# A change to a kernel

A Trainium2 kernel in raw Bass. Each change is traced through the code before it is run; then its result is given, and at the end why.

## The inputs

From the reference program:

~~~python
D_MODEL = 1024
BATCH = 1
SEQ = 256
DEPTH = 2
DEC_BATCH = 1
DEC_SEQ = 512
PAST_LEN = 128
GRID_W = 64
N_MIXERS = 2
N_RET_LAYERS = (DEPTH + 1) // 2
N_NA_LAYERS = DEPTH // 2
RET_HEADS = 4
RET_QK_DIM = D_MODEL // RET_HEADS
RET_V_DIM = 2 * D_MODEL // RET_HEADS
RET_CHUNK = 128
ROPE_THETA = 10000.0
NA_HEADS = 16
NA_HEAD_DIM = D_MODEL // NA_HEADS
NA_MAX_ROWS = 8
NA_WIN_COLS = 16
NA_Q_COLS = 16
NA_BAND_COLS = 32
N_EXPERTS = 16
EC_CAPACITY = 2
D_FF_EXPERT = D_MODEL
PLE_DIM = 256
NORM_EPS = 1e-6
kernel_name = "hybrid_retention_natten_ec_encoder"
F32 = jnp.float32
_drawn_inputs = setup_inputs
def setup_inputs(seed: int = 0) -> dict:
    key = jax.random.key(seed)
    ks = jax.random.split(key, 24)
    def nrm(k, shape, scale):
        return jax.random.normal(k, shape, F32) * scale
    def gain(k, shape):
        return 1.0 + 0.05 * jax.random.normal(k, shape, F32)
    D = D_MODEL
    base_logit = jnp.asarray(np.log(2.0 ** (5 + np.arange(RET_HEADS)) - 1.0), F32)
    return {
        "x_prompt": nrm(ks[0], (BATCH, SEQ, D), 1.0),
        "x_sample": nrm(ks[1], (DEC_BATCH, DEC_SEQ, D), 1.0),
        "p_prompt": nrm(ks[2], (DEPTH, BATCH, SEQ, PLE_DIM), 1.0),
        "p_sample": nrm(ks[3], (DEPTH, DEC_BATCH, DEC_SEQ, PLE_DIM), 1.0),
        "ret_w_in": nrm(ks[4], (N_RET_LAYERS, D, 6 * D), D ** -0.5),
        "ret_decay_logit": base_logit[None, None, :] + nrm(ks[5], (N_RET_LAYERS, 2, RET_HEADS), 0.1),
        "ret_gn_w": gain(ks[6], (N_RET_LAYERS, 2 * D)),
        "ret_w_out": nrm(ks[7], (N_RET_LAYERS, 2 * D, D), (2 * D) ** -0.5),
        "na_w_in": nrm(ks[8], (N_NA_LAYERS, D, 3 * D), D ** -0.5),
        "na_rpb": nrm(ks[9], (N_NA_LAYERS, NA_HEADS, 2 * NA_MAX_ROWS - 1, 2 * NA_WIN_COLS - 1), 0.1),
        "na_w_out": nrm(ks[10], (N_NA_LAYERS, D, D), D ** -0.5),
        "mix_norm": gain(ks[11], (DEPTH, D)),
        "ffn_norm": gain(ks[12], (DEPTH, D)),
        "ple_norm": gain(ks[13], (DEPTH, D)),
        "router_w": nrm(ks[14], (DEPTH, D, N_EXPERTS), D ** -0.5),
        "exp_w_gate": nrm(ks[15], (DEPTH, N_EXPERTS, D, D_FF_EXPERT), D ** -0.5),
        "exp_w_up": nrm(ks[16], (DEPTH, N_EXPERTS, D, D_FF_EXPERT), D ** -0.5),
        "exp_w_down": nrm(ks[17], (DEPTH, N_EXPERTS, D_FF_EXPERT, D), D_FF_EXPERT ** -0.5),
        "ple_w_up": nrm(ks[18], (DEPTH, PLE_DIM, D), PLE_DIM ** -0.5),
        "ple_w_gate": nrm(ks[19], (DEPTH, D, D), D ** -0.5),
        "final_norm": gain(ks[20], (D,)),
    }
def setup_inputs(seed=0):
    import zlib
    import numpy as np
    out = dict(_drawn_inputs(seed))
    spreads = {}
    factors = {'na_rpb': 3.38, 'ple_norm': 3.877}
    for name, (base, spread) in spreads.items():
        noise = np.random.default_rng([zlib.crc32(name.encode()), seed]).standard_normal(out[name].shape)
        drawn = base * np.exp(spread * noise) if base else spread * noise
        out[name] = __import__('jax').numpy.asarray(drawn.astype(out[name].dtype))
    for name, factor in factors.items():
        out[name] = (out[name] * factor).astype(out[name].dtype)
    return out
~~~

## The kernel

This version passes the check below. Parts that the changes do not touch are left out, as marked.

~~~python
from contextlib import ExitStack
import numpy as np
import concourse.bass as bass
from concourse import mybir
ALU = mybir.AluOpType
ACT = mybir.ActivationFunctionType
AX_X = mybir.AxisListType.X
F32 = mybir.dt.float32
F32R = mybir.dt.float32r
BF16 = mybir.dt.bfloat16
U32 = mybir.dt.uint32
P = 128
D = 1024
DT = D // P
SEQ_P, SEQ_S = 256, 512
TOK = SEQ_P + SEQ_S
TT = TOK // P
GROUPS = [(0, SEQ_P), (SEQ_P, SEQ_S)]
HALF = 512
EPS = 1e-6
RET_HEADS, RET_DK, RET_DV = 4, 256, 512
STRIP = SEQ_S + SEQ_S - P
STRIP0 = SEQ_S - P
# ... lines 24 to 29 stand in the diff
RPB_A, RPB_B = 15, 31
RPB_PAD = 64
WIDE_S, WIDE_P = 3 * COLS_S, 3 * COLS_P
A_P = 2 * ROWS_P - 1
A0_P = RPB_A // 2 - (ROWS_P - 1)
EXPERTS = 16
CAP_P, CAP_S = 2 * SEQ_P // EXPERTS, 2 * SEQ_S // EXPERTS
CAP = CAP_P + CAP_S
# ... lines 38 to 40 left out
NA_KEYS = [(0, 2, 0), (0, 2, 256), (2, 2, 512), (2, 3, 768), (3, 3, 768), (4, 2, 1152)]
MASK_W = 1408
def at(base, per, i):
    return base + i * per if per else base
# ... lines 45 to 48 left out
    def add(self, phase, keys, passes=1):
        places = [place for _, place in keys]
        local = {}
        for key, place in keys:
            local[place] = local.get(place, 0) + 1
            per = places.count(place) if passes > 1 else 0
            self.where[phase, key] = (place, self.count[place] + local[place], per)
        for place, n in local.items():
            self.count[place] += n * passes
    def get(self, phase, key, i):
        place, first, per = self.where[phase, key]
        return place, first, per, at(first, per, i)
class Chain:
    def __init__(self, eng, sem):
        self.eng, self.sem, self.base, self.local, self.i, self.per = eng, sem, 0, 0, 0, 0
# ... lines 64 to 67 left out
    def enter(self, i, per):
        self.base += self.local
        self.local, self.i, self.per = 0, i, per
    def leave(self, passes):
        assert self.local == self.per, (self.local, self.per)
        self.base += self.per * passes
        self.local, self.i, self.per = 0, 0, 0
def psum_keys(keys):
    return [(k, n % 8) for n, k in enumerate(keys)]
def ret_keys():
    keys = []
    for g, (_, n) in enumerate(GROUPS):
# ... lines 80 to 82 left out
        for t in range(nt + 1):
            if t < nt:
                keys.append(("o", g, t))
            if t:
                keys.append(("tr", g, t - 1))
        keys += [("out", g, t, f) for f in range(2) for t in range(nt)]
# ... lines 89 to 115 stand in the diff
          exp_w_down, ple_w_up, ple_w_gate, final_norm, rope_cos, rope_sin, row_minus_col, col_mask,
          y_prompt, y_sample):
    ctx = ExitStack()
    with ctx:
        def sb(name, shape, dt=F32):
            return ctx.enter_context(nc.sbuf_tensor(name, shape, dt))
        def sem(name):
            return ctx.enter_context(nc.semaphore(name))
        rows_normed = [nc.dram_tensor(f"rows_normed{l}", [TOK, D], F32, kind="Internal").ap() for l in range(2)]
        rows_summed = [nc.dram_tensor(f"rows_summed{l}", [TOK, D], F32, kind="Internal").ap() for l in range(2)]
        bias_s = nc.dram_tensor("bias_s", [COLS_S, NA_HEADS, RPB_A, WIDE_S], F32, kind="Internal").ap()
        bias_p = nc.dram_tensor("bias_p", [COLS_P, NA_HEADS, A_P, WIDE_P], F32, kind="Internal").ap()
# ... lines 128 to 134 left out
        d_parts = put("d_parts", [P, 2, 2, 2048], 16, F32R)
        xt = [put(f"xt{k}", [P, DT, TOK], 96 + 24 * k, F32R) for k in range(2)]
# ... lines 137 to 140 left out
        bias = put("bias", [P, QUAD, 8 * WIDE_S + 4 * WIDE_P], 176)
# ... lines 142 to 169 left out
        n_qk = put("n_qk", [P, 4, TOK], 48)
        n_v = put("n_v", [P, TT, 256], 60)
        n_ot = put("n_ot", [P, DT, TOK], 66)
        n_s = put("n_s", [P, 2, 3 * P], 90)
        n_p = put("n_p", [P, 2, 3 * P], 168)
        n_pt = put("n_pt", [P, 2, 3 * P], 171)
        n_o = put("n_o", [P, 2, 256], 174)
# ... lines 177 to 200 left out
        bank = [ctx.enter_context(nc.psum_tensor(f"bank{b}", [P, HALF], F32)) for b in range(8)]
        psum, slot = Plan(8), Plan(6)
# ... lines 203 to 213 left out
        psum.add("norm0", norm_uses)
        psum.add("ret", psum_keys(ret_keys()), RET_HEADS)
        psum.add("norm1", norm_uses)
        plan_moe(0)
# ... lines 218 to 224 stand in the diff
        psum.add("norm5", norm_uses)
        plan_ple(1)
        for l in range(2):
            slot.add(f"moe{l}", [(s, s) for s in range(6)], EXPERTS)
        chunks = {"ret": [], "ple": [], "na": [], "naout": []}
        for g, (_, n) in enumerate(GROUPS):
            nt = n // P
# ... lines 232 to 250 stand in the diff
        bank_free = [sem(f"bank_free{b}") for b in range(8)]
        slot_full = [sem(f"slot_full{s}") for s in range(6)]
        raw_full = [sem(f"raw_full{b}") for b in range(2)]
        part_h, part_l = sem("part_h"), sem("part_l")
        part_used = sem("part_used")
# ... lines 256 to 258 left out
        na_tl = sem("na_tl")
# ... lines 260 to 283 left out
        moe_y_free = [sem(f"moe_y_free{l}") for l in range(2)]
        resid_saved = [sem(f"resid_saved{l}") for l in range(2)]
# ... lines 286 to 292 stand in the diff
                pe.wait_ge(bank_free[b], at(first - 1, per, i))
            return bank[b], bank_full[b]
        def filled(eng, phase, key, i=0):
            b, _, _, n = psum.get(phase, key, i)
            eng.wait_ge(bank_full[b], n)
            return bank[b], bank_free[b]
        def matmuls_done(eng, phase, key, i=0):
            b, _, _, n = psum.get(phase, key, i)
            eng.wait_ge(bank_full[b], n)
        def drained(eng, phase, key, i=0):
            b, _, _, n = psum.get(phase, key, i)
            eng.wait_ge(bank_free[b], n)
        def split_done(eng, l, s, e):
            eng.wait_ge(moe_wl[l], at(2 * s + 2, 12, e))
        def parts_free(eng, l, c, phase, e):
            c = c - 3
            if c % 2 == 0:
                eng.wait_ge(moe_wused[l], at(c // 2 + 1, 6, e))
            else:
# ... lines 312 to 317 stand in the diff
        def part_free(eng, phase, end_phase, c, i=0, kind=None, before=0):
            end = chunks[kind or phase][c][1]
            if end is None:
                _, first, per, _ = goes_on.get(phase, c, 0)
                eng.wait_ge(part_used, at(first - before * per, per, i))
            else:
                b, first, per, _ = psum.get(end_phase, end, 0)
                eng.wait_ge(bank_full[b], at(first - before * per, per, i))
        def high_of_chunk(act, phase, c, i=0, dst=None, n=2048, src=None):
            k = max(k for (ph, (cc, k)) in raw_loads.where if ph == phase and cc == c)
            b, first, per, _ = raw_loads.get(phase, (c, k), 0)
# ... lines 329 to 335 stand in the diff
        def natural_rows(src_p, src_s, tiles):
            return [(src_p.rearrange("(t p) d -> p t d", p=P), tiles[:, 0:2, :]),
                    (src_s.rearrange("(t p) d -> p t d", p=P), tiles[:, 2:TT, :])]
        def grid_rows(src_p, src_s, tiles):
# ... lines 340 to 356 left out
        def _(sp):
            sp.dma_start(resid[:, 0:2, :], x_prompt[0].rearrange("(t p) d -> p t d", p=P)).then_inc(x_in[0], 16)
            sp.dma_start(resid[:, 2:TT, :], x_sample[0].rearrange("(t p) d -> p t d", p=P)).then_inc(x_in[1], 16)
# ... lines 360 to 366 stand in the diff
                    sp.dma_start(dst[:, :, k * n:(k + 1) * n], src).then_inc(raw_full[b], 16)
            def ret_chunk(c, h):
                w = ret_w_in[0]
                k, half = c % 8 // 2, c % 2
# ... lines 371 to 405 left out
            def ple_loads(l, order):
                w = ple_w_gate[l]
                srcs = [block_of(ple_w_up[l], 0, 2, 0, D)] + [block_of(w, 4 * k, 4, f * HALF, HALF)
# ... lines 409 to 412 left out
                sp.wait_ge(moe_added[l], 16 * EXPERTS)
                rows = grid_rows if order else natural_rows
                src = rows_summed[l]
                for g, (dram, tiles) in row_pairs(rows(src[0:SEQ_P, :], src[SEQ_P:TOK, :], resid)):
                    sp.dma_start(tiles, dram).then_inc(resid_in[l][g], 16)
                split_done(sp, l, 5, EXPERTS - 1)
                for g, (dram, tiles) in row_pairs(rows(p_prompt[l, 0], p_sample[l, 0], e_p)):
                    sp.dma_start(tiles, dram).then_inc(p_in[l], 16)
                for c in range(2, 5):
                    raw_free(sp, f"ple{l}", c - 2)
                    chunk(f"ple{l}", c, srcs[c])
# ... lines 424 to 452 stand in the diff
        def _(pool):
            chain = Chain(pool, pool_step)
# ... lines 455 to 490 left out
            def mixture(l, order):
# ... lines 492 to 501 left out
                def scatter(phase, e, n):
# ... lines 503 to 508 left out
                    pool.wait_ge(moe_added[l], at(16, 16, n))
# ... lines 510 to 514 left out
                with pool.Fori(0, EXPERTS - 2) as e:
                    chain.enter(e, 2)
                    matmuls_done(pool, f"moe{l}", "x1", e)
                    gather(e + 2)
                    scatter(f"moe{l}", e, e)
# ... lines 520 to 532 stand in the diff
            with pool.Fori(0, RET_HEADS) as h:
                chain.enter(h, TT)
                for t in range(TT):
                    pool.wait_ge(ret_var, at(t + 1, TT, h))
                    hold(pool)
                    rsqrt(mv[:, t % 2, 1:2], 1.0, mvr[:, t % 2:t % 2 + 1], t).then_inc(ret_rstd, 1)
                chain.leave(RET_HEADS)
            norm(1, 0, 0)
# ... lines 541 to 551 stand in the diff
            outs = [y_prompt[0, 0:P], y_prompt[0, P:SEQ_P]] + [y_sample[0, t * P:(t + 1) * P] for t in range(4)]
            for t in range(TT):
                pool.wait_ge(norm_sq[6], t + 1)
                rsqrt(sumsq[:, t:t + 1], 1.0 / D, rstd[:, t:t + 1], t).then_inc(norm_rs[6], 1)
# ... lines 556 to 560 left out
        def _(act):
# ... lines 562 to 672 left out
            def embedding(l):
# ... lines 674 to 677 left out
                for f in range(2):
# ... lines 679 to 681 left out
                    for t in range(TT):
                        if f or t >= 2:
                            u = TT * f + t - 2
                            drained(act, f"ple{l}", ("u", u % TT, u // TT))
                        b, done = filled(act, f"ple{l}", ("g", t, f))
                        nc.scalar.activation(e_sig[:, t % 2, :], b[:, :], ACT.Sigmoid).then_inc(done, 1)
                    if f == 0:
                        part_free(act, f"ple{l}", f"ple{l}", 2, kind="ple")
                        high_of_chunk(act, f"ple{l}", 4)
            norm(1, 0)
            mixture(0)
            embedding_weights(0)
# ... lines 694 to 744 stand in the diff
            embedding_weights(1)
            norm(5)
# ... lines 747 to 749 left out
        def _(pe):
            def transposes(phase, key, srcs, i=0, w=P):
                b, full = fill(pe, phase, key, i)
                for c, src in enumerate(srcs):
                    k = src.shape[0]
                    last = nc.tensor.transpose(b[:, c * w:(c + 1) * w], src, ident[0:k, 0:k])
                last.then_inc(full, 1)
            def product(phase, key, lhs, rhs, i=0, m=P):
                b, full = fill(pe, phase, key, i)
# ... lines 759 to 770 left out
            def part_products(parts, x, phase, keys, tiles, weights_stay, first, last, i=0, done=None, m=P):
                for n, key in enumerate(keys):
                    if first:
                        b, full = fill(pe, phase, key, i)
                    else:
                        b, full = bank[psum.get(phase, key, i)[0]], bank_full[psum.get(phase, key, i)[0]]
                    for j in range(tiles):
                        for wk, xk in ((0, 0), (1, 0), (0, 1)):
                            w = parts[wk][:, j, :]
                            y = x(xk, n, j)
                            lhs, rhs = (parts[wk][:, j, weights_stay(n)], y) if weights_stay else (y, w)
                            ins = nc.tensor.matmul(b[0:m, 0:rhs.shape[-1]], lhs, rhs,
                                                   start=(first and j == 0 and wk == xk == 0),
                                                   stop=(last and j == tiles - 1 and xk == 1))
                    if last:
                        ins.then_inc(full, 1)
                if not last and done is not None:
# ... lines 788 to 794 stand in the diff
                for g, (first, n) in enumerate(GROUPS):
                    nt = n // P
                    def two_chunks(c, keys, x, weights_stay=None):
# ... lines 798 to 804 left out
                    pe.wait_ge(ret_rot, at(2 * g + 2, 4, h))
# ... lines 806 to 886 left out
            def embedding(l):
# ... lines 888 to 891 left out
                for f in range(2):
                    keys = [("g", t, f) for t in range(TT)]
                    part_products(chunk_parts(f"ple{l}", 1 + 2 * f), lambda k, t, j: xt[k][:, j, t * P:(t + 1) * P],
                                  f"ple{l}", keys, 4, None, True, False, done=part_used)
                    parts = chunk_parts(f"ple{l}", 2 + 2 * f)
                    for t in range(TT):
                        part_products(parts, lambda k, n, j: xt[k][:, 4 + j, t * P:(t + 1) * P],
                                      f"ple{l}", keys[t:t + 1], 4, None, False, True)
                        if f == 0:
                            drained(pe, f"ple{l}", ("pt", t))
# ... lines 902 to 905 left out
            mixture(0)
            norm(2)
# ... lines 908 to 970 stand in the diff
            embedding(1)
        @block.vector
        def _(dve):
# ... lines 974 to 1165 left out
            def embedding(l):
# ... lines 1167 to 1172 left out
                for f in range(2):
                    low_of_chunk(dve, f"ple{l}", 3 + f)
                    for t in range(TT):
# ... lines 1176 to 1181 left out
                        drained(dve, f"ple{l}", ("u", t, f))
                        r = resid[:, t, f * HALF:(f + 1) * HALF]
                        v.tensor_tensor(r, r, e_prod[:, t % 2, :], ALU.add).then_inc(ple_add[l], 1)
# ... lines 1185 to 1187 left out
            norm(2)
            embedding(0)
            for c in range(2):
# ... lines 1191 to 1241 stand in the diff
                v.tensor_tensor(xt[1][:, :, s_t], n_ot[:, :, s_t], xt[0][:, :, s_t].bitcast(F32), ALU.subtract)\
# ... lines 1243 to 1255 stand in the diff
            norm(5)
            embedding(1)
            norm(6)
def shape_constants():
    half = RET_DK // 2
# ... lines 1261 to 1279 left out
def kernel(**inputs):
# ... lines 1281 to 1287 left out
    for name, a in given.items():
        arrays[f"in_{name}"] = a
        args.append(nc.dram_tensor(f"in_{name}", a.shape, mybir.dt.from_np(a.dtype), kind="ExternalInput").ap())
    for name, rows in (("y_prompt", SEQ_P), ("y_sample", SEQ_S)):
        args.append(nc.dram_tensor(name, (1, rows, D), F32, kind="ExternalOutput").ap())
# ... lines 1293 to 1295 left out
~~~

## The check

Each version is built for the chip and then run in the instruction-level simulator with its race detector on. The run must end, and the outputs must be finite and agree with the reference within bounds. A version can fail by a data race, a semaphore race, a deadlock, NaN or inf, wrong values, a read of memory that it has not written, or a refusal by the build. The simulator fills memory that was never written with NaN and refuses most reads of bytes that still belong to an earlier tile.

## Change 1, to the kernel above

~~~diff
--- before.py
+++ after.py
@@ -24,6 +24,7 @@
 GRID_W = 64
 NA_HEADS, NA_DH = 16, 64
 QUAD = 4
+QUADS = NA_HEADS // QUAD
 ROWS_P, ROWS_S = SEQ_P // GRID_W, SEQ_S // GRID_W
 COLS_P, COLS_S = P // ROWS_P, P // ROWS_S
 NA_WIN = 16
@@ -89,27 +90,46 @@
     return keys
 def na_units():
     return [(t, h) for t in range(TT) for h in range(QUAD)]
-def na_keys():
-    keys = [("qk", f, n) for f in range(4) for n in range(2)] + [("v", t) for t in range(TT)]
+NA_STEPS = TT * QUAD + 4
+NA_DENSE = {2 * f + half: (("qk", f), (half,)) for f in range(4) for half in range(2)}
+NA_DENSE.update({8: (("v", 2), (0, 1)), 9: (("v", 3), (0, 1)), 10: (("v", 4), (0,)), 11: (("v", 4), (1,)),
+                 12: (("v", 5), (0,)), 13: (("v", 5), (1,))})
+NA_NEXT = [("nqk", f) for f in range(4)] + [("nv", t) for t in range(2)]
+NA_DENSE.update({15 + 2 * k + half: (key, (half,)) for k, key in enumerate(NA_NEXT) for half in range(2)})
+NA_SPLITS = {1: (0, ("s", 1)), 4: (1, ("qk", 1)), 8: (2, ("qk", 3)), 14: (3, ("v", 5)), 19: (4, ("nqk", 1)),
+             23: (5, ("nqk", 3))}
+def na_step(u, more):
     units = na_units()
-    for u in range(len(units) + 3):
-        if u < len(units):
+    n = len(units)
+    part = lambda k: units[k] if 0 <= k < n else None
+    dense = NA_DENSE.get(u)
+    if dense and not more and dense[0][0][0] == "n":
+        dense = None
+    before = NA_DENSE.get(u - 1)
+    ready = before[0] if before and before[1][-1] == 1 and (more or before[0][0][0] != "n") else None
+    return part(u), part(u - 2), part(u - 3), part(u - 4), dense, ready
+def na_keys(more):
+    keys = []
+    for u in range(NA_STEPS):
+        score, trans, out, close, dense, _ = na_step(u, more)
+        if score:
             keys.append(("s", u))
-        if 2 <= u < len(units) + 2:
+        if trans:
             keys.append(("pt", u - 2))
-        if u >= 3:
-            if units[u - 3][1] == 0:
-                keys.append(("o", units[u - 3][0]))
-            if units[u - 3][1] == QUAD - 1:
-                keys.append(("tr", units[u - 3][0]))
-    place = {"qk": [0, 1, 2, 3, 4, 5, 6, 7], "v": [0, 1, 2, 3, 4, 5], "s": [0, 1, 2], "pt": [3, 4],
-             "o": [5, 6], "tr": [7]}
+        if out and out[1] == 0:
+            keys.append(("o", out[0]))
+        if close and close[1] == QUAD - 1:
+            keys.append(("tr", close[0]))
+        if dense and dense[1][0] == 0:
+            keys.append(dense[0])
+    place = {"s": [0, 1], "pt": [2, 3], "o": [4, 5], "tr": [6]}
     seen = {}
     out = []
     for k in keys:
         n = seen.get(k[0], 0)
         seen[k[0]] = n + 1
-        out.append((k, place[k[0]][n % len(place[k[0]])]))
+        banks = place.get(k[0], [7])
+        out.append((k, banks[n % len(banks)]))
     return out
 def build(nc, x_prompt, x_sample, p_prompt, p_sample, ret_w_in, ret_decay_logit, ret_gn_w, ret_w_out,
           na_w_in, na_rpb_padded, na_w_out, mix_norm, ffn_norm, ple_norm, router_w, exp_w_gate, exp_w_up,
@@ -218,7 +238,9 @@
         psum.add("norm2", norm_uses)
         plan_ple(0)
         psum.add("norm3", norm_uses)
-        psum.add("na", na_keys(), NA_HEADS // QUAD)
+        psum.add("na0", [(k, 7) for k in NA_NEXT])
+        psum.add("na", na_keys(True), QUADS - 1)
+        psum.add("nal", na_keys(False))
         psum.add("naout", psum_keys([("out", t, f) for f in range(2) for t in range(TT)]))
         psum.add("norm4", norm_uses)
         plan_moe(1)
@@ -232,19 +254,24 @@
             chunks["ret"] += [(2, None), (2, ("qk", g, 3)), (1, None), (1, ("v", g, nt - 1)),
                               (1, None), (1, ("g", g, nt - 1)), (1, ("out", g, nt - 1, 0)), (1, ("out", g, nt - 1, 1))]
         chunks["ple"] = [(1, ("u", TT - 1, 1)), (1, None), (1, ("g", TT - 1, 0)), (1, None), (1, ("g", TT - 1, 1))]
-        chunks["na0"] = [(1, ("qk", 1, 1)), (1, ("qk", 3, 1))]
-        chunks["na"] = [(1, None), (1, ("v", TT - 1)), (1, ("qk", 1, 1)), (1, ("qk", 3, 1))]
-        chunks["naout"] = [(1, None), (1, ("out", TT - 1, 1))]
+        chunks["na0"] = [(1, ("nqk", 1)), (1, ("nqk", 3)), (1, ("nv", 1)), (1, None)]
+        chunks["na"] = [(1, None)] * 6
+        chunks["nal"] = [(1, None)] * 2
+        chunks["naout"] = [(1, None), (1, ("out", TT - 1, 0)), (1, None), (1, ("out", TT - 1, 1))]
         raw_loads, splits_n, goes_on = Plan(2), Plan(1), Plan(1)
+        def buffer_of(phase, c):
+            return (c + (phase[0] == "n")) % 2
         def plan_chunks(phase, kind, passes=1):
-            raw_loads.add(phase, [((c, k), c % 2) for c, (n, _) in enumerate(chunks[kind]) for k in range(n)], passes)
+            raw_loads.add(phase, [((c, k), buffer_of(phase, c)) for c, (n, _) in enumerate(chunks[kind]) for k in range(n)],
+                          passes)
             splits_n.add(phase, [(c, 0) for c in range(len(chunks[kind]))], passes)
-            more = [("first", 0)] if kind == "naout" else []
-            goes_on.add(phase, more + [(c, 0) for c, (_, end) in enumerate(chunks[kind]) if end is None], passes)
+            if phase[0] != "n" or phase == "naout":
+                goes_on.add(phase, [(c, 0) for c, (_, end) in enumerate(chunks[kind]) if end is None], passes)
         plan_chunks("ret", "ret", RET_HEADS)
         plan_chunks("ple0", "ple")
         plan_chunks("na0", "na0")
-        plan_chunks("na", "na", NA_HEADS // QUAD)
+        plan_chunks("na", "na", QUADS - 1)
+        plan_chunks("nal", "nal")
         plan_chunks("naout", "naout")
         plan_chunks("ple1", "ple")
         bank_full = [sem(f"bank_full{b}") for b in range(8)]
@@ -286,7 +313,7 @@
         resid_in = [[sem(f"resid_in{l}_{g}") for g in range(2)] for l in range(2)]
         p_in = [sem(f"p_in{l}") for l in range(2)]
         ple_add = [sem(f"ple_add{l}") for l in range(2)]
-        na_bias, na_max, na_exp = sem("na_bias"), sem("na_max"), sem("na_exp")
+        na_bias, na_max, na_exp = [sem(f"na_bias{g}") for g in range(2)], sem("na_max"), sem("na_exp")
         def fill(pe, phase, key, i=0):
             b, first, per, _ = psum.get(phase, key, i)
             if first > 1 or per:
@@ -312,6 +339,11 @@
                 matmuls_done(eng, phase, MOE_USES[c // 2], e if phase[0] == "m" else 0)
         def hold(eng):
             eng.sem_inc(held, 1)
+        def prompt_ready(eng, keys, q):
+            per = psum.get("na", ("nqk", 0), 0)[2]
+            for key in keys:
+                b, first, _, _ = psum.get("na0", key, 0)
+                eng.wait_ge(bank_free[b], at(first, per, q))
         def raw_free(eng, phase, c, i=0):
             _, _, _, n = splits_n.get(phase, c, i)
             eng.wait_ge(part_l, n)
@@ -329,7 +361,7 @@
             act.wait_ge(raw_full[b], at(16 * first, 16 * per, i))
             nc.scalar.copy(d_parts[:, b, 0, 0:n] if dst is None else dst, raw[:, b, 0:n]).then_inc(part_h, 1)
         def low_of_chunk(dve, phase, c, i=0, dst=None, n=2048):
-            b = c % 2
+            b = buffer_of(phase, c)
             high, low = (d_parts[:, b, 0, 0:n], d_parts[:, b, 1, 0:n]) if dst is None else dst
             dve.wait_ge(part_h, splits_n.get(phase, c, i)[3])
             nc.vector.tensor_tensor(low, raw[:, b, 0:n], high.bitcast(F32), ALU.subtract).then_inc(part_l, 1)
@@ -360,7 +392,7 @@
             def block_of(w, t0, nt, first, n):
                 return w.rearrange("(t p) f -> p t f", p=P)[:, bass.ds(t0, nt), bass.ds(first, n)]
             def chunk(phase, c, *srcs):
-                b = c % 2
+                b = buffer_of(phase, c)
                 nt, n = srcs[0].shape[1], srcs[0].shape[2]
                 dst = raw[:, b, 0:nt * n * len(srcs)].rearrange("p (t f) -> p t f", t=nt)
                 for k, src in enumerate(srcs):
@@ -424,29 +456,34 @@
             sp.wait_ge(rw_l, 1)
             moe_loads(0, "ret", ("out", 1, 3, 1), RET_HEADS - 1)
             ple_loads(0, 1)
-            w = na_w_in[0]
-            for c in range(2):
-                raw_free(sp, "ple0", 4 - c)
-                chunk("na0", c, block_of(w, 0, DT, c * D, 256))
-            last = NA_HEADS // QUAD - 1
-            def na_chunks(q, before, nexts):
-                for c in range(4):
+            def qkv(which, q):
+                return block_of(na_w_in[0], 0, DT, q * 256 + "qkv".index(which) * D, 256)
+            for c, which in enumerate("qkvq"):
+                if c < 2:
+                    raw_free(sp, "ple0", 3 + c)
+                else:
+                    raw_free(sp, "na0", c - 2)
+                chunk("na0", c, qkv(which, 0))
+            def na_chunks(q, phase, i, prior):
+                srcs = [qkv("k", q), qkv("v", q)]
+                if phase == "na":
+                    srcs += [qkv(which, q + 1) for which in "qkvq"]
+                for c, src in enumerate(srcs):
                     if c < 2:
-                        before(c)
-                        chunk("na", c, block_of(w, 4 * c, 4, q * 256 + 2 * D, 256))
+                        prior(c)
                     else:
-                        raw_free(sp, "na", c - 2, q)
-                        chunk("na", c, nexts[c - 2])
-            def next_qk(q):
-                return [block_of(w, 0, DT, q * 256 + k * D, 256) for k in range(2)]
-            na_chunks(0, lambda c: raw_free(sp, "na0", c), next_qk(1))
-            with sp.Fori(1, last) as q:
-                na_chunks(q, lambda c: raw_free(sp, "na", c + 2, q - 1), next_qk(q + 1))
-            w_out = [block_of(na_w_out[0], 4 * k, 4, f * HALF, HALF) for f in range(2) for k in range(2)]
-            na_chunks(last, lambda c: raw_free(sp, "na", c + 2, last - 1), w_out[0:2])
-            for c in range(2):
-                raw_free(sp, "na", c + 2, last)
-                chunk("naout", c, w_out[2 + c])
+                        raw_free(sp, phase, c - 2, i)
+                    chunk(phase, c, src)
+            na_chunks(0, "na", 0, lambda c: raw_free(sp, "na0", 2 + c))
+            with sp.Fori(1, QUADS - 1) as q:
+                na_chunks(q, "na", q, lambda c: raw_free(sp, "na", 4 + c, q - 1))
+            na_chunks(QUADS - 1, "nal", 0, lambda c: raw_free(sp, "na", 4 + c, QUADS - 2))
+            for c in range(4):
+                if c < 2:
+                    raw_free(sp, "nal", c)
+                else:
+                    raw_free(sp, "naout", c - 2)
+                chunk("naout", c, block_of(na_w_out[0], 4 * (c % 2), 4, c // 2 * HALF, HALF))
             moe_loads(1, "naout", ("out", TT - 1, 1), 0)
             ple_loads(1, 0)
         @block.gpsimd
@@ -520,13 +557,13 @@
                     chain.leave(EXPERTS - 2)
                 scatter(f"moe{l}", EXPERTS - 2, EXPERTS - 2)
                 scatter(f"last{l}", 0, EXPERTS - 1)
-            def load_bias(q):
-                for rows, cols, table, w, lo in ((ROWS_S, COLS_S, bias_s, WIDE_S, 0),
-                                                 (ROWS_P, COLS_P, bias_p, WIDE_P, 8 * WIDE_S)):
-                    for r in range(rows):
-                        a = rows - 1 - r
-                        src = table[:, bass.ds(q * QUAD, QUAD), a:a + rows, :].rearrange("c h a w -> c h (a w)")
-                        pool.dma_start(bias[r * cols:(r + 1) * cols, :, lo:lo + rows * w], src).then_inc(na_bias, 16)
+            def load_bias(q, g):
+                rows, cols, table, w, lo = ((ROWS_P, COLS_P, bias_p, WIDE_P, 8 * WIDE_S),
+                                            (ROWS_S, COLS_S, bias_s, WIDE_S, 0))[g]
+                for r in range(rows):
+                    a = rows - 1 - r
+                    src = table[:, bass.ds(q * QUAD, QUAD), a:a + rows, :].rearrange("c h a w -> c h (a w)")
+                    pool.dma_start(bias[r * cols:(r + 1) * cols, :, lo:lo + rows * w], src).then_inc(na_bias[g], 16)
             norm(0)
             matmuls_done(pool, "norm0", ("t", TT - 1, 1))
             pool.dma_start(r_gn[:, :], ret_gn_w.broadcast_to([P, 2 * D])).then_inc(gn_in, 16)
@@ -541,11 +578,13 @@
             mixture(0, 0)
             norm(2)
             pool.wait_ge(bias_table, 16 * (COLS_S + COLS_P))
-            load_bias(0)
+            for g in range(2):
+                load_bias(0, g)
             norm(3)
-            with pool.Fori(1, NA_HEADS // QUAD) as q:
-                drained(pool, "na", ("s", len(na_units()) - 1), q - 1)
-                load_bias(q)
+            with pool.Fori(0, QUADS - 1) as q:
+                for g, last_unit in enumerate((2 * QUAD - 1, TT * QUAD - 1)):
+                    drained(pool, "na", ("s", last_unit), q)
+                    load_bias(q + 1, g)
             norm(4, 1, 1)
             mixture(1, 1)
             norm(5)
@@ -694,51 +733,64 @@
             norm(2)
             embedding(0)
             for c in range(2):
-                part_free(act, "ple0", "ple0", 4 - c, kind="ple")
+                part_free(act, "ple0", "ple0", 3 + c, kind="ple")
                 high_of_chunk(act, "na0", c)
             norm(3)
-            units = na_units()
-            with act.Fori(0, NA_HEADS // QUAD) as q:
-                for c in range(2):
-                    matmuls_done(act, "na", ("qk", 2 * c + 1, 1), q)
-                    if c == 0:
-                        for f in range(2):
-                            for k, (a, w) in enumerate(((0, 512), (512, 256))):
-                                b, done = filled(act, "na", ("qk", f, k), q)
-                                nc.scalar.mul(n_qk[:, f, a:a + w], b[:, 0:w], NA_DH ** -0.5).then_inc(done, 1)
-                    high_of_chunk(act, "na", c, q, n=1024)
-                for t in range(0, TT, 2):
-                    b, done = filled(act, "na", ("v", t), q)
-                    nc.scalar.copy(n_v[:, t, :], b[:, 0:256]).then_inc(done, 1)
-                for u in range(len(units) + 3):
-                    if 2 <= u < len(units) + 2 and u % 2 == 0:
-                        w = NA_KEYS[units[u - 2][0]][1] * P
-                        b, done = filled(act, "na", ("pt", u - 2), q)
+            def product_out(phase, key, q, i=0):
+                kind, k = key
+                a, w = (0, SEQ_P) if kind[0] == "n" else (SEQ_P, SEQ_S)
+                if kind[-1] == "k" and k < 2:
+                    b, done = filled(act, phase, key, i)
+                    nc.scalar.mul(n_qk[:, k, a:a + w], b[:, 0:w], NA_DH ** -0.5).then_inc(done, 1)
+                elif kind[-1] == "v" and k % 2 == 0:
+                    b, done = filled(act, phase, key, i)
+                    nc.scalar.copy(n_v[:, k, :], b[:, 0:256]).then_inc(done, 1)
+            for c in range(2, 4):
+                matmuls_done(act, "na0", ("nqk", 2 * c - 3))
+                if c == 2:
+                    for f in range(2):
+                        product_out("na0", ("nqk", f), 0)
+                high_of_chunk(act, "na0", c)
+            product_out("na0", ("nv", 0), 0)
+            def attention(phase, q, i):
+                n = len(na_units())
+                for u in range(NA_STEPS):
+                    score, trans, _, close, _, ready = na_step(u, phase == "na")
+                    if ready:
+                        product_out(phase, ready, q, i)
+                    if trans and u % 2 == 0:
+                        w = NA_KEYS[trans[0]][1] * P
+                        b, done = filled(act, phase, ("pt", u - 2), i)
                         nc.scalar.copy(n_pt[:, 0, 0:w], b[:, 0:w]).then_inc(done, 1)
-                    if u < len(units):
-                        t, h = units[u]
+                    if score:
+                        t, h = score
                         w = NA_KEYS[t][1] * P
-                        act.wait_ge(na_max, at(u + 1, len(units), q))
+                        act.wait_ge(na_max, at(u + 1, n, q))
                         if u >= 2:
-                            matmuls_done(act, "na", ("pt", u - 2), q)
+                            matmuls_done(act, phase, ("pt", u - 2), i)
                         nc.scalar.activation(n_p[:, u % 2, 0:w], n_s[:, u % 2, 0:w], ACT.Exp, bias=nmx[:, u % 2:u % 2 + 1],
                                              accum_out=den[:, t % 2, h:h + 1]).then_inc(na_exp, 1)
-                    if u in (6, 12):
-                        part_free(act, "na", "na", u // 6 - 1, q)
-                        high_of_chunk(act, "na", u // 6 + 1, q)
-                    if u >= 3 and units[u - 3][1] == QUAD - 1:
-                        t = units[u - 3][0]
-                        b, done = filled(act, "na", ("tr", t), q)
+                    if u in NA_SPLITS:
+                        c, before = NA_SPLITS[u]
+                        if phase == "na" or c < 2:
+                            matmuls_done(act, phase, before, i)
+                            high_of_chunk(act, phase, c, i)
+                        elif c < 4:
+                            matmuls_done(act, phase, before, i)
+                            high_of_chunk(act, "naout", c - 2)
+                    if close and close[1] == QUAD - 1:
+                        t = close[0]
+                        b, done = filled(act, phase, ("tr", t), i)
                         nc.scalar.copy(n_ot[:, bass.ds(q * 2, 2), t * P:(t + 1) * P],
                                        b[:, 0:2 * P].rearrange("p (f n) -> p f n", f=2)).then_inc(done, 1)
+            with act.Fori(0, QUADS - 1) as q:
+                attention("na", q, q)
+            attention("nal", QUADS - 1, 0)
             for t in range(TT):
-                drained(act, "na", ("tr", TT - 1), NA_HEADS // QUAD - 1)
+                drained(act, "nal", ("tr", t))
                 nc.scalar.copy(xt[0][:, :, t * P:(t + 1) * P], n_ot[:, :, t * P:(t + 1) * P]).then_inc(na_th, 1)
-            for c in range(2):
-                if c == 0:
-                    act.wait_ge(part_used, goes_on.get("naout", "first", 0)[3])
-                else:
-                    matmuls_done(act, "naout", ("out", TT - 1, 0))
+            for c in range(2, 4):
+                part_free(act, "naout", "naout", c - 2)
                 high_of_chunk(act, "naout", c)
             norm(4, 1)
             mixture(1)
@@ -788,7 +840,7 @@
                     ins.then_inc(done, 1)
             def chunk_parts(phase, c, i=0, tiles=4, wide=HALF):
                 pe.wait_ge(part_l, splits_n.get(phase, c, i)[3])
-                return [d_parts[:, c % 2, k, 0:tiles * wide].rearrange("p (t f) -> p t f", t=tiles) for k in range(2)]
+                return [d_parts[:, buffer_of(phase, c), k, 0:tiles * wide].rearrange("p (t f) -> p t f", t=tiles) for k in range(2)]
             pe.wait_ge(ident_set, 2)
             norm(0)
             with pe.Fori(0, RET_HEADS) as h:
@@ -908,63 +960,84 @@
             embedding(0)
             norm(3)
             units = na_units()
-            with pe.Fori(0, NA_HEADS // QUAD) as q:
-                for c in range(2):
-                    pe.wait_ge(part_l, at(splits_n.get("na0", c, 0)[1], 4, q))
-                    parts = [d_parts[:, c, k, :].rearrange("p (t f) -> p t f", t=DT) for k in range(2)]
-                    for f in range(2):
-                        for k2, (a, w) in enumerate(((0, 512), (512, 256))):
-                            part_products(parts, lambda k, n, j: xt[k][:, j, a:a + w], "na", [("qk", 2 * c + f, k2)],
-                                          DT, lambda n: slice(f * P, (f + 1) * P), True, True, q)
-                for half in range(2):
-                    part_products(chunk_parts("na", half, q, 4, 256),
-                                  lambda k, t, j: xt[k][:, 4 * half + j, t * P:(t + 1) * P],
-                                  "na", [("v", t) for t in range(TT)], 4, None, half == 0, half == 1, q, part_used)
-                for f in range(4):
-                    for c in range(2):
-                        drained(pe, "na", ("qk", f, c), q)
-                for t in range(TT):
-                    drained(pe, "na", ("v", t), q)
-                for u in range(len(units) + 3):
-                    if u < len(units):
-                        t, h = units[u]
+            def dense(key, halves, phase, parts, i=0):
+                kind, n = key
+                first, w = (0, SEQ_P) if kind[0] == "n" else (SEQ_P, SEQ_S)
+                for half in halves:
+                    half_parts = [x[:, 4 * half:4 * half + 4, :] for x in parts]
+                    if kind[-1] == "k":
+                        part_products(half_parts, lambda k, m, j: xt[k][:, 4 * half + j, first:first + w], phase, [key], 4,
+                                      lambda m: slice(n % 2 * P, (n % 2 + 1) * P), half == 0, half == 1, i)
+                    else:
+                        part_products(half_parts, lambda k, m, j: xt[k][:, 4 * half + j, n * P:(n + 1) * P], phase, [key], 4,
+                                      None, half == 0, half == 1, i)
+            def chunk_of(key, phase, q, i):
+                kind, n = key
+                if kind == "qk" and n < 2:
+                    pe.wait_ge(part_l, at(splits_n.get("na0", 3, 0)[1], len(chunks["na"]), q))
+                    return [d_parts[:, buffer_of("na0", 3), k, :].rearrange("p (t f) -> p t f", t=DT) for k in range(2)]
+                c = {"qk": 0, "v": 1, "nqk": 2 + n // 2, "nv": 4}[kind]
+                return chunk_parts(phase, c, i, DT, 256)
+            for k, key in enumerate(NA_NEXT):
+                dense(key, (0, 1), "na0", chunk_parts("na0", k // 2, 0, DT, 256))
+            def attention(phase, q, i):
+                for u in range(NA_STEPS):
+                    score, trans, out, close, product_now, _ = na_step(u, phase == "na")
+                    if u == 0:
+                        prompt_ready(pe, [("nqk", f) for f in range(4)], q)
+                    if u == 3:
+                        prompt_ready(pe, [("nv", t) for t in range(2)], q)
+                    if u == 2 * QUAD:
+                        dense(*product_now, phase, chunk_of(product_now[0], phase, q, i), i)
+                        for f in range(4):
+                            drained(pe, phase, ("qk", f), i)
+                    if score:
+                        t, h = score
                         k0, nk, m0 = NA_KEYS[t]
-                        b, full = fill(pe, "na", ("s", u), q)
+                        b, full = fill(pe, phase, ("s", u), i)
                         a = h % 2 * NA_DH
                         nc.tensor.matmul(b[:, 0:nk * P], ident16[:, :], mask[:, m0:m0 + nk * P], start=True, stop=False)
                         nc.tensor.matmul(b[:, 0:nk * P], n_qk[a:a + NA_DH, h // 2, t * P:(t + 1) * P],
                                          n_qk[a:a + NA_DH, 2 + h // 2, k0 * P:(k0 + nk) * P],
                                          start=False, stop=True).then_inc(full, 1)
-                    if 2 <= u < len(units) + 2:
+                    if trans:
                         v = u - 2
-                        nk = NA_KEYS[units[v][0]][1]
                         pe.wait_ge(na_exp, at(v + 1, len(units), q))
-                        transposes("na", ("pt", v), [n_p[:, v % 2, k * P:(k + 1) * P] for k in range(nk)], q)
-                    if u >= 3:
+                        transposes(phase, ("pt", v), [n_p[:, v % 2, k * P:(k + 1) * P] for k in range(NA_KEYS[trans[0]][1])], i)
+                    if out:
                         v = u - 3
-                        t, h = units[v]
+                        t, h = out
                         k0, nk, _ = NA_KEYS[t]
                         if h == 0:
-                            o_bank, o_full = fill(pe, "na", ("o", t), q)
-                        drained(pe, "na", ("pt", v), q)
+                            o_bank, o_full = fill(pe, phase, ("o", t), i)
+                            for k in range(k0, k0 + nk):
+                                if k >= 2:
+                                    drained(pe, phase, ("v", k), i)
+                        drained(pe, phase, ("pt", v), i)
                         for k in range(nk):
                             last = nc.tensor.matmul(o_bank[:, h * NA_DH:(h + 1) * NA_DH], n_pt[:, v % 2, k * P:(k + 1) * P],
                                                     n_v[:, k0 + k, h * NA_DH:(h + 1) * NA_DH],
                                                     start=(k == 0), stop=(k == nk - 1))
                         if h == QUAD - 1:
                             last.then_inc(o_full, 1)
-                            drained(pe, "na", ("o", t), q)
-                            transposes("na", ("tr", t), [n_o[:, t % 2, k * P:(k + 1) * P] for k in range(2)], q)
-            for f in range(2):
-                for half in range(2):
-                    phase, c, i = ("na", 2 + half, NA_HEADS // QUAD - 1) if f == 0 else ("naout", half, 0)
-                    parts = chunk_parts(phase, c, i)
-                    for t in range(TT):
-                        if f == half == 0:
-                            pe.wait_ge(na_tl, t + 1)
-                        part_products(parts, lambda k, n, j: xt[k][:, 4 * half + j, t * P:(t + 1) * P], "naout",
-                                      [("out", t, f)], 4, None, half == 0, half == 1,
-                                      done=part_used if t == TT - 1 else None)
+                    if close and close[1] == QUAD - 1:
+                        t = close[0]
+                        drained(pe, phase, ("o", t), i)
+                        transposes(phase, ("tr", t), [n_o[:, t % 2, k * P:(k + 1) * P] for k in range(2)], i)
+                    if product_now and u != 2 * QUAD:
+                        dense(*product_now, phase, chunk_of(product_now[0], phase, q, i), i)
+            with pe.Fori(0, QUADS - 1) as q:
+                attention("na", q, q)
+            attention("nal", QUADS - 1, 0)
+            for c in range(4):
+                f, half = c // 2, c % 2
+                parts = chunk_parts("naout", c)
+                for t in range(TT):
+                    if c == 0:
+                        pe.wait_ge(na_tl, t + 1)
+                    part_products(parts, lambda k, n, j: xt[k][:, 4 * half + j, t * P:(t + 1) * P], "naout",
+                                  [("out", t, f)], 4, None, half == 0, half == 1,
+                                  done=part_used if t == TT - 1 else None)
             norm(4)
             mixture(1)
             norm(5)
@@ -1191,51 +1264,69 @@
                 low_of_chunk(dve, "na0", c)
             norm(3)
             units = na_units()
-            with dve.Fori(0, NA_HEADS // QUAD) as q:
-                chain.enter(q, len(units) + TT)
-                low_of_chunk(dve, "na", 0, q, n=1024)
-                for f in range(2, 4):
-                    for c, (a, w) in enumerate(((0, 512), (512, 256))):
-                        b, done = filled(dve, "na", ("qk", f, c), q)
-                        v.tensor_copy(n_qk[:, f, a:a + w], b[:, 0:w]).then_inc(done, 1)
-                low_of_chunk(dve, "na", 1, q, n=1024)
-                for t in range(1, TT, 2):
-                    b, done = filled(dve, "na", ("v", t), q)
-                    v.tensor_copy(n_v[:, t, :], b[:, 0:256]).then_inc(done, 1)
-                dve.wait_ge(na_bias, at(16 * (ROWS_P + ROWS_S), 16 * (ROWS_P + ROWS_S), q))
-                for u in range(len(units) + 3):
-                    if u < len(units):
-                        t, h = units[u]
+            def product_out(phase, key, i=0):
+                kind, k = key
+                a, w = (0, SEQ_P) if kind[0] == "n" else (SEQ_P, SEQ_S)
+                if kind[-1] == "k" and k >= 2:
+                    b, done = filled(dve, phase, key, i)
+                    v.tensor_copy(n_qk[:, k, a:a + w], b[:, 0:w]).then_inc(done, 1)
+                elif kind[-1] == "v" and k % 2 == 1:
+                    b, done = filled(dve, phase, key, i)
+                    v.tensor_copy(n_v[:, k, :], b[:, 0:256]).then_inc(done, 1)
+            low_of_chunk(dve, "na0", 2)
+            for f in range(2, 4):
+                product_out("na0", ("nqk", f))
+            low_of_chunk(dve, "na0", 3)
+            product_out("na0", ("nv", 1))
+            def attention(phase, q, i):
+                for u in range(NA_STEPS):
+                    score, trans, _, close, _, ready = na_step(u, phase == "na")
+                    if ready:
+                        product_out(phase, ready, i)
+                    if score:
+                        t, h = score
+                        g = int(t >= 2)
+                        if h == 0 and t in (0, 2):
+                            n_dmas = (ROWS_P, ROWS_S)[g]
+                            dve.wait_ge(na_bias[g], at(16 * n_dmas, 16 * n_dmas, q))
                         k0, nk, _ = NA_KEYS[t]
-                        rows, cols, wide_, lo = ((ROWS_P, COLS_P, WIDE_P, 8 * WIDE_S) if t < 2
-                                                 else (ROWS_S, COLS_S, WIDE_S, 0))
+                        rows, cols, wide_, lo = ((ROWS_P, COLS_P, WIDE_P, 8 * WIDE_S),
+                                                 (ROWS_S, COLS_S, WIDE_S, 0))[g]
                         bb = bias[:, h, lo:lo + rows * wide_].rearrange("p (r k c) -> p k r c", r=rows, c=cols)
                         rel = k0 - t + 1
-                        b, done = filled(dve, "na", ("s", u), q)
+                        b, done = filled(dve, phase, ("s", u), i)
                         if u >= 2:
                             dve.wait_ge(na_exp, at(u - 1, len(units), q))
                         scored = n_s[:, u % 2, 0:nk * P].rearrange("p (k r c) -> p k r c", k=nk, c=cols)
                         scores = b[:, 0:nk * P].rearrange("p (k r c) -> p k r c", k=nk, c=cols)
                         v.tensor_tensor(scored, scores, bb[:, rel:rel + nk], ALU.add).then_inc(done, 1)
-                        drained(dve, "na", ("s", u), q)
+                        drained(dve, phase, ("s", u), i)
                         chain.link(v.tensor_reduce(mx[:, u % 2:u % 2 + 1], n_s[:, u % 2, 0:nk * P], AX_X, ALU.max))
                         v.tensor_scalar(nmx[:, u % 2:u % 2 + 1], mx[:, u % 2:u % 2 + 1], -1.0, None, ALU.mult)\
                             .then_inc(na_max, 1)
-                    if u in (6, 12):
-                        low_of_chunk(dve, "na", u // 6 + 1, q)
-                    if 2 <= u < len(units) + 2 and u % 2 == 1:
-                        w = NA_KEYS[units[u - 2][0]][1] * P
-                        b, done = filled(dve, "na", ("pt", u - 2), q)
+                    if trans and u % 2 == 1:
+                        w = NA_KEYS[trans[0]][1] * P
+                        b, done = filled(dve, phase, ("pt", u - 2), i)
                         v.tensor_copy(n_pt[:, 1, 0:w], b[:, 0:w]).then_inc(done, 1)
-                    if u >= 3 and units[u - 3][1] == QUAD - 1:
-                        t = units[u - 3][0]
-                        b, done = filled(dve, "na", ("o", t), q)
+                    if close and close[1] == QUAD - 1:
+                        t = close[0]
+                        b, done = filled(dve, phase, ("o", t), i)
                         chain.link(v.reciprocal(rden[:], den[:, t % 2, :]))
                         v.tensor_tensor(n_o[:, t % 2, :].rearrange("p (h d) -> p h d", h=QUAD),
                                         b[:, 0:256].rearrange("p (h d) -> p h d", h=QUAD),
                                         rden[:].rearrange("p (h a) -> p h a", a=1).broadcast_to([P, QUAD, NA_DH]),
                                         ALU.mult).then_inc(done, 1)
-                chain.leave(NA_HEADS // QUAD)
+                    if u in NA_SPLITS:
+                        c = NA_SPLITS[u][0]
+                        if phase == "na" or c < 2:
+                            low_of_chunk(dve, phase, c, i)
+                        elif c < 4:
+                            low_of_chunk(dve, "naout", c - 2)
+            with dve.Fori(0, QUADS - 1) as q:
+                chain.enter(q, len(units) + TT)
+                attention("na", q, q)
+                chain.leave(QUADS - 1)
+            attention("nal", QUADS - 1, 0)
             for t in range(TT):
                 dve.wait_ge(na_th, t + 1)
                 s_t = slice(t * P, (t + 1) * P)
@@ -1243,13 +1334,12 @@
                     .then_inc(na_tl, 1)
             for f in range(2):
                 if f == 0:
-                    low_of_chunk(dve, "naout", 0)
+                    for c in range(2, 4):
+                        low_of_chunk(dve, "naout", c)
                 for t in range(TT):
                     b, done = filled(dve, "naout", ("out", t, f))
                     r = resid[:, t, f * HALF:(f + 1) * HALF]
                     v.tensor_tensor(r, r, b[:, :], ALU.add).then_inc(done, 1)
-                if f == 0:
-                    low_of_chunk(dve, "naout", 1)
             norm(4)
             mixture(1, 1)
             embedding_weights(1)
~~~

### Trace

1. Hunks in order.
- `QUADS = 4`; new `NA_STEPS = 28`, `NA_DENSE`, `NA_SPLITS`, `na_step`. `na_keys` now places s on banks 0,1, pt on 2,3, o on 4,5, tr on 6, and every dense product on bank 7.
- `psum.add` for "na0" (six keys, all bank 7), "na" (3 passes), "nal".
- Chunk tables and `buffer_of`: raw/d_parts parity flips for phases that begin with "n"; `goes_on` is filtered.
- `na_bias` becomes two semaphores; `prompt_ready` is new.
- SP loads: four na0 chunks, six per na pass, two for nal, four for naout.
- Pool: `load_bias(q, g)` per group.
- ACT, PE and DVE: a na0 prologue, then a software-pipelined `attention`, then the naout order.

2. Buffer parity. `(c + 1) % 2` for na phases gives na0 c0..c3 buffers 1,0,1,0, and na c0..c5 buffers 1,0,1,0,1,0. SP's `raw_free(sp, "ple0", 3 + c)` frees buffers 1 and 0, matching na0 c0 and c1. ACT waits with `part_free(act, "ple0", "ple0", 3 + c, kind="ple")`, the same parity. This closes.

3. Does a stale split reach the queries? `qk` 0,1 read buffer 0 and wait `at(splits_n.get("na0", 3, 0)[1], len(chunks["na"]), q)`. With na0 c3 as split number N, pass q waits N+6q. Pass q-1's c5 is N+6+6(q-1) = N+6q. The numbers agree, for nal (q=3, N+18) too.

4. Does a split overwrite parts still in use? In `NA_SPLITS`:
- c0 (buffer 1) waits s1, which PE issues after the last nv product.
- c1 (buffer 0) waits qk1, its last reader.
- c2 waits qk3 and c3 waits v5.
- c4 waits nqk1 (steps 17, 18) and c5 waits nqk3 (steps 21, 22).

Matmuls complete in program order, as the Trainium skill's TensorE page states, so each wait covers the earlier reads. In nal, c2 and c3 become naout 0 and 1 under the same waits and parity.

5. `prompt_ready` arithmetic. Bank 7 has six na0 uses, N0+1..N0+6, then 14 per na pass (4 qk, 4 v, 6 next). Pass q waits N0+1+14q for nqk0; pass q-1's nqk0 is N0+6+14(q-1)+9, which is the same number. nv0: N0+5+14q against N0+6+14(q-1)+13. Equal.

6. The na0 prologue, run by hand, since its six products now share one bank. The plan is `psum.add("na0", [(k, 7) for k in NA_NEXT])`. Let N0 be the uses of bank 7 before it. The required counts are nqk0 = N0+1, nqk1 = N0+2, nqk2 = N0+3, and so on; per is 0.

PE runs `for k, key in enumerate(NA_NEXT): dense(key, (0, 1), "na0", ...)`.
- nqk0: `fill` waits bank_free[7] >= N0. Both halves run, and the last matmul raises bank_full[7] to N0+1.
- nqk1: half 0 has `first` true, so it calls `fill`, whose line is `pe.wait_ge(bank_free[b], at(first - 1, per, i))`. That is bank_free[7] >= N0+1, so nqk0 must have been drained.

7. Who drains nqk0? `product_out` splits the work: ACT takes `kind[-1] == "k" and k < 2`, DVE takes `k >= 2`. nqk0 therefore belongs to ACT. ACT's code after `norm(3)` is:

`for c in range(2, 4): matmuls_done(act, "na0", ("nqk", 2 * c - 3))`, and only after that, `if c == 2: for f in range(2): product_out("na0", ("nqk", f), 0)`.

At c=2 the key is ("nqk", 1). `matmuls_done` waits bank_full[7] >= N0+2, which only PE's finished nqk1 can supply.

So ACT waits for nqk1 to finish before it drains nqk0, while PE waits for nqk0 to be drained before it starts nqk1.

8. Could another increment open either wait? bank_full[7] is raised by PE when a use of that bank ends, and PE is in order behind the blocked `fill`. bank_free[7] is raised by whoever drains a use. DVE in the prologue runs `low_of_chunk(dve, "na0", 2)`, which waits part_h from ACT's `high_of_chunk(act, "na0", 2)`, itself after the blocked wait; DVE's own drains are of nqk2 and nqk3. Pool loads bias and then waits `drained(pool, "na", ("s", 7), q)`, raising nothing here. SP only loads.

The removed code used the same order, `matmuls_done(act, "na", ("qk", 2 * c + 1, 1), q)` before the `mul`, but its eight qk products lay on banks 0 to 7, so no `fill` among them needed an earlier drain. With one bank the order is circular. The guard `if first > 1 or per:` does not skip the wait: nqk1 has first >= 2.

9. Does the cycle also sit in `attention`? There `product_out(phase, ready, q, i)` comes at the start of a step and the split's `matmuls_done` later. At step 2 ACT drains qk0; at step 4 it drains qk1 and then waits qk1. That order is free of the cycle. The fault is in the prologue only.

10. Remaining places, briefly.
- Bias: g=0 reload waits s7 and g=1 waits s23. DVE is strict FIFO, and the two column ranges (`8 * WIDE_S` onward, and below it) are disjoint. Counts 16·4 and 16·8 per pass match the waits.
- den: t's close is at step 4t+7, and slot t%2 is rewritten by the exp of step 4t+8, which waits na_max issued by DVE after that close.
- Chain: 24 reduces + 6 reciprocals = 30 = `len(units) + TT`.
- v drains: t=2's first output, step 11, needs v2 and v3, drained at steps 9 and 10.
- naout: DVE takes splits 2 and 3 before draining f=0. The f=0 products use banks 0 to 5 and need no naout drain, so split 3's wait on ("out", 5, 0) is met.

11. Weighing. Every other access traced is ordered. The prologue cycle rests on printed lines: ACT's wait for bank_full[7] = N0+2, placed before its own drain of nqk0, against PE's wait for bank_free[7] = N0+1. It depends on no timing and is met once norm(3) is over, before any attention step. The forecast is a hang: the run should stop with ACT and PE waiting on each other.

Verdict before the run: it deadlocks (chance of passing: 3 in 100).

### Result

The version deadlocked.

~~~text
DeadlockException: Deadlock detected!
simulate(): machine quiescent with 45 timeline(s) still parked — deadlock:
  core 0 I-1612: parked on SemWait { wait: SyncWait { sync_type: semaphore, id: 107, ant_name: Some("bank_full7"), wait_mode: sem_ge_imm, wait_value: Some(49), wait_reg: None }, receive_overhead_ns: 4 }
  core 0 I-396: parked on SemWait { wait: SyncWait { sync_type: semaphore, id: 125, ant_name: Some("part_l"), wait_mode: sem_ge_imm, wait_value: Some(72), wait_reg: None }, receive_overhead_ns: 0 }
  core 0 I-4428: parked on SemWait { wait: SyncWait { sync_type: semaphore, id: 115, ant_name: Some("bank_free7"), wait_mode: sem_ge_imm, wait_value: Some(48), wait_reg: None }, receive_overhead_ns: 29 }
~~~

## Trying a fix

Step 7 found it. The `bank_full7` wait for 49 is ACT's N0+2 and the `bank_free7` wait for 48 is PE's N0+1, with N0 = 47. `part_l` at 72 is SP behind na0's third split. ACT must drain both query products before `matmuls_done`.

~~~diff
--- before.py
+++ after.py
@@ -747,8 +747,8 @@
                     nc.scalar.copy(n_v[:, k, :], b[:, 0:256]).then_inc(done, 1)
             for c in range(2, 4):
-                matmuls_done(act, "na0", ("nqk", 2 * c - 3))
                 if c == 2:
                     for f in range(2):
                         product_out("na0", ("nqk", f), 0)
+                matmuls_done(act, "na0", ("nqk", 2 * c - 3))
                 high_of_chunk(act, "na0", c)
             product_out("na0", ("nv", 0), 0)
~~~

ACT drains nqk0, PE fills nqk1, ACT drains it and splits chunk 2. DVE can then drain nqk2 and nqk3, which opens chunk 3 and both value products. The parts still wait for their last readers and no count changes. The risk is a fault in `attention` or at the handover to left-out code, which this hang hid; the printed waits there close, so a pass is likely. Chance of passing: 88 in 100.

The patched version passed the check.

The pass confirms that ACT's order in the prologue was the fault, and that `attention` and the handover to naout run to the end in the simulator; the patched version was not run on a chip. The patch cures the cycle. It adds no wait and gives up no part of the change: `matmuls_done` still stands before the split. Only nqk0 had to be drained before `matmuls_done`, not both query products as the try says; draining nqk1 first as well does no harm. No other printed place waits for a later bank 7 product before it drains an earlier one.

## Why change 1 failed

A use of a bank can start only when the use before it has been drained, by the line of `fill`. An engine that drains a product must therefore not first wait for a later product on the same bank. The rule comes from the code.

The removed loop also waited before its `mul`, but its eight qk products lay on banks 0 to 7, so no `fill` among them needed another of the eight to be drained.

A chip would likely hang too (not run): the waits are in the program, and the Trainium skill's page on debugging hangs lists unsatisfiable semaphore waits as a cause.

The trace in hindsight. The forecast was right, and by the right cause. Steps 6 and 7 decided it.

A detail in step 8 is false: "DVE's own drains are of nqk2 and nqk3". DVE's prologue also drains nv1, through `product_out("na0", ("nv", 1))`; this too comes after the cycle, so the conclusion holds.

The other numbers that bear on the waits recount correctly: 14 uses of bank 7 per pass, 6 splits per pass, and 30 chain links.

The failing run never reached `attention`, so it tested nothing of what steps 3 to 5, 9 and 10 say of it. The patched version ran through `attention` unchanged and passed, which agrees with those steps.

To carry over. When products that had separate PSUM banks are put on one bank, check every engine that drains them: it must not wait for a later product on that bank before it drains an earlier one that the later product's `fill` needs freed.
